# A change to a kernel

A Trainium2 kernel in raw Bass. Each change is traced through the code before it is run; then its result is given, and at the end why.

## The inputs

From the reference program:

~~~python
D_MODEL = 1024
BATCH = 1
SEQ = 256
DEPTH = 1
DEC_BATCH = 8
DEC_SEQ = 8
PAST_LEN = 2048
PAGE_SIZE = 128
D_MIX = D_MODEL
CONV_W = D_MIX // 2
CONV_GROUPS = 8
CONV_K = 3
LRU_W = D_MIX - CONV_W
LRU_HEADS = 8
LRU_HEAD_DIM = LRU_W // LRU_HEADS
LRU_CONV_K = 4
LRU_C = 8.0
N_EXPERTS = 32
TOP_K = 4
D_FF = D_MODEL
SWIGLU_LIMIT = 7.0
SWIGLU_ALPHA = 1.702
MOE_BLOCK = 128
LN_EPS = 1e-5
RMS_EPS = 1e-6
DEEPNORM_ALPHA = (2.0 * DEPTH) ** 0.25
DEEPNORM_BETA = (8.0 * DEPTH) ** -0.25
IN_COLS = 3 * CONV_W + 2 * LRU_W
kernel_name = "hybrid_conv_rglru_moe_decoder_step"
~~~

The reference program's inputs, by name, type and shape:

~~~text
x_prompt: float32 [1, 256, 1024]
x_sample: float32 [8, 8, 1024]
state_conv_a: float32 [1, 8, 2, 512]
state_conv_b: float32 [1, 8, 3, 512]
state_lru_h: float32 [1, 8, 512]
w_in: float32 [1, 1024, 2560]
conv_a_w: float32 [1, 3, 512]
conv_b_w: float32 [1, 4, 512]
conv_b_b: float32 [1, 512]
lru_wa: float32 [1, 8, 64, 64]
lru_ba: float32 [1, 512]
lru_wi: float32 [1, 8, 64, 64]
lru_bi: float32 [1, 512]
lru_lambda: float32 [1, 512]
gn_a: float32 [1, 512]
gn_b: float32 [1, 512]
w_out: float32 [1, 1024, 1024]
ln1_g: float32 [1, 1024]
ln1_b: float32 [1, 1024]
router_w: float32 [1, 1024, 32]
router_b: float32 [1, 32]
exp_w_gate: float32 [1, 32, 1024, 1024]
exp_b_gate: float32 [1, 32, 1024]
exp_w_up: float32 [1, 32, 1024, 1024]
exp_b_up: float32 [1, 32, 1024]
exp_w_down: float32 [1, 32, 1024, 1024]
exp_b_down: float32 [1, 32, 1024]
ln2_g: float32 [1, 1024]
ln2_b: float32 [1, 1024]
~~~

## The kernel

This version passes the check below. Parts that the changes do not touch are left out, as marked.

~~~python
import math
from contextlib import ExitStack
import concourse.bass as bass
from concourse import mybir
P = 128
D = 1024
CH = D // P
SEQ = 256
NB, DS = 8, 8
T = SEQ + NB * DS
TILES = [(0, 128), (128, 128), (256, 64)]
CW = 512
CT = CW // P
HIST = 3
SEG = HIST + DS
S0 = HIST + SEQ
FW = S0 + NB * SEG
OW = FW - HIST
NE, TOPK = 32, 4
UT = 64
MAXU = NE + T * TOPK // UT
TABW = MAXU + 2
HALF = D // 2
SLOTW = 4 * D
NSLOT = 6
ALPHA = 2.0 ** 0.25
LIMIT, SWISH = 7.0, 1.702
LN_EPS, RMS_EPS = 1e-5, 1e-6
LRU_C = 8.0
GELU_A, GELU_B = 0.044715, math.sqrt(2.0 / math.pi)
ROW_WA, ROW_WB, ROW_CB, ROW_BA, ROW_BI, ROW_LAM, ROW_GA, ROW_GB = 0, 3, 7, 8, 9, 10, 11, 12
ROW_SA, ROW_SB, ROW_H0, ROWS = 13, 29, 53, 61
OUT_PA, OUT_PB, OUT_PH, OUT_SA, OUT_SB, OUT_SH, OUTS = 0, 2, 5, 6, 22, 46, 54
IN_GROUPS = [(3, 3), (4, 4), (2, 5), (0, 3), (1, 4)]
LRU_BANKS = [(4, 5), (6, 1), (0, 0)]
CONV_BANKS = [(2, 3), (4, 5), (0, 0)]
LOGIT_BANKS = [1, 7, 3]
SUM_BANKS = [(5, 6), (7, 4), (2, 2)]
SUM_ORDER = (0, 1, 2)
PRIOR = [0, 0, 0, 3, 2, 2]
FIRST_BANKS = (4, 5, 6, 7)
NORM_ORDER = (0, 2, 1)
def hybrid_layer(nc, a):
    fp32, bf16 = mybir.dt.float32, mybir.dt.bfloat16
    i32, u32 = mybir.dt.int32, mybir.dt.uint32
    ALU, ACT, AX = mybir.AluOpType, mybir.ActivationFunctionType, mybir.AxisListType
    with ExitStack() as ctx:
        def sb(name, shape, dt=fp32):
            return ctx.enter_context(nc.sbuf_tensor(name, shape, dt))
        def sem(name):
            return ctx.enter_context(nc.semaphore(name))
# ... lines 52 to 80 left out
        AREA = 15600
        area = sb("area", [P, AREA])
        at = [0]
        def carve(parts, *dims):
            n = math.prod(dims)
            v = area[0:parts, at[0]:at[0] + n]
            at[0] += n
            assert at[0] <= AREA, at[0]
            return v if len(dims) == 1 else v.rearrange("p (a b) -> p a b", b=dims[1])
        xl_pad = carve(P, CT, FW)
        cv_pad = carve(P, CT, FW)
# ... lines 92 to 150 left out
        bank = [ctx.enter_context(nc.psum_tensor(f"bank{i}", [P, 512], fp32)) for i in range(8)]
        S = {n: sem(n) for n in (
# ... lines 153 to 159 left out
            "x1t_psum x1t_act part_psum part_ok logit_psum top_ok exp_ok chosen_ok rank_psum "
            "expert_col_ok expert_psum tab_ok bias_in bias_split gu_bias_used down_bias_in gates_T_psum gates_T_ok "
            "hi_ok low_zero parts_ok "
            "sel_ok "
            "gate_done gate_free up_done up_free sig_done glu_ok hid_ok "
            "member_ok gathered rows_ok xu_psum xu_ok hu_psum hu_ok y_done y_ok "
            "gated_ok spread_psum spread_ok combined total_ok "
            "ln2_centred ln2_var ln2_rstd ln2_norm out_dma dve_step act_step pool_step").split()}
        slot_loaded = [sem(f"slot_loaded{i}") for i in range(NSLOT)]
# ... lines 169 to 177 left out
        def slot_src(s, e):
            m = experts[s // 2]
            rows = m[e, (s % 2) * HALF:(s % 2 + 1) * HALF, :] if isinstance(e, int) else \
                m[bass.ds(e, 1), (s % 2) * HALF:(s % 2 + 1) * HALF, :].rearrange("o k n -> (o k) n")
            return rows.rearrange("(p c) n -> p (c n)", p=P)
        def slot(s):
            return ring[:, s, :].rearrange("p (c n) -> p c n", n=D)
        def sample_cols(v_, j):
            w_ = v_[:, j, S0:OW]
            return bass.AP(tensor=w_.tensor, offset=w_.offset, ap=[w_.ap[0], (SEG, NB), (1, DS)])
        @block.sync
        def _(sp):
            for t, (t0, n) in enumerate(TILES):
                src = a["x_prompt"][0, t0:t0 + n, :] if t < 2 else a["x_sample"].rearrange("b s d -> (b s) d")
                sp.dma_start(x[0:n, t, :], src).then_inc(x_in[t], 16)
            for i, (g, s) in enumerate(IN_GROUPS[:3]):
                group = ring[:, s, :].rearrange("p (c n) -> p c n", n=CW)
                if i == 0:
                    for c in range(CH):
                        sp.dma_start(group[:, c, :], w_in_v[:, c, g * CW:(g + 1) * CW])\
                            .then_inc(first_rows[c] if c < CH - 1 else slot_loaded[s], 16)
                    continue
                if i == 1:
# ... lines 201 to 240 left out
            def expert_load(e, before):
                used = sp.value_load(units_through[0:1, before], min_val=1, max_val=MAXU)
                for s in range(NSLOT):
                    sp.wait_ge(half_used[s // 2] if s % 2 == 0 else S[product_done[s // 2]], used)
                    sp.dma_start(ring[:, s, :], slot_src(s, e)).then_inc(slot_loaded[s], 16)
            expert_load(1, slice(0, 1))
            with sp.Fori(2, NE) as e:
                expert_load(e, bass.ds(e - 1, 1))
            for t in (1, 0, 2):
                t0, n = TILES[t]
                sp.wait_ge(ln2_ok[t], 1)
                dst = a["y_prompt"][0, t0:t0 + n, :] if t < 2 else a["y_sample"].rearrange("b s d -> (b s) d")
                sp.dma_start(dst, total[0:n, t, :]).then_inc(S["out_dma"], 16)
            sp.wait_ge(S["out_dma"], 48)
            sp.wait_ge(S["states_dma"], 96)
        @block.gpsimd
        def _(pool):
            g = nc.gpsimd
            step = [0]
            def settle(ins):
                step[0] += 1
                ins.then_inc(S["pool_step"], 1)
                pool.wait_ge(S["pool_step"], step[0])
# ... lines 264 to 274 left out
            g.tensor_copy(iota_s[:, :], iota_i[:, 0:UT]).then_inc(S["consts_ok"], 1)
            g.tensor_scalar(unit_steps[:, :], iota_i[:, 1:T // UT], UT, None, ALU.mult).then_inc(S["consts_ok"], 1)
            pool.wait_ge(S["consts_ok"], 5)
            settle(g.iota(iota_i[:, 0:TABW], pattern=[[UT, TABW]], base=1, channel_multiplier=0))
# ... lines 279 to 291 left out
            def put(col, n, src):
                return g.tensor_copy(states[:, :, col:col + n], src)
            def put_samples(j, col, n, src, first_col):
                return g.tensor_copy(
                    states[:, j, col:col + n * NB].rearrange("p (b k) -> p b k", k=n),
                    src.rearrange("p (b s) -> p b s", s=SEG)[:, :, first_col:first_col + n])
# ... lines 298 to 319 left out
        def _(act):
            s_ = nc.scalar
            step = [0]
            def settle(ins):
                step[0] += 1
                ins.then_inc(S["act_step"], 1)
                act.wait_ge(S["act_step"], step[0])
# ... lines 327 to 336 left out
            for t in range(3):
                act.wait_ge(S["xt_psum"], t + 1)
                if t < 2:
                    s_.copy(xT[:, 4:8, t * P:(t + 1) * P], bank[2 * t + 1][:, :].rearrange("p (c n) -> p c n", c=4))\
                        .then_inc(S["xt_act"], 1)
                else:
                    s_.copy(xT[:, 4:8, 2 * P:T], bank[5][:, 0:256].rearrange("p (c n) -> p c n", c=4))\
                        .then_inc(S["xt_act"], 1)
# ... lines 345 to 356 left out
            def gate_sigmoids(j):
                act.wait_ge(S["gates_psum"], j + 1)
                s_.activation(decay[:, j, :], bank[4][:, 0:OW], ACT.Sigmoid, bias=chan[:, j, ROW_BA:ROW_BA + 1])
                s_.activation(drive[:, j, :], bank[5][:, 0:OW], ACT.Sigmoid, bias=chan[:, j, ROW_BI:ROW_BI + 1])\
                    .then_inc(S["sig_ok"], 1)
# ... lines 362 to 395 left out
            def send_states():
                    act.wait_ge(S["states_psum"], 1)
                    s_.copy(states_out, bank[6][0:OUTS, :]).then_inc(S["states_sb"], 1)
                    act.wait_ge(S["states_sb"], 1)
                    for name, col, n in (("prompt_conv_a", OUT_PA, 2), ("prompt_conv_b", OUT_PB, 3),
                                         ("prompt_lru_h", OUT_PH, 1),
                                         ("sample_conv_a", OUT_SA, 16), ("sample_conv_b", OUT_SB, 24),
                                         ("sample_lru_h", OUT_SH, 8)):
                        dst = a[name][0]
                        if "conv" in name:
                            dst = dst.rearrange("b k c -> (b k) c")
                        act.dma_start(dst, states_out[col:col + n, :]).then_inc(S["states_dma"], 16)
            def x1t(t):
                act.wait_ge(S["x1t_psum"], NORM_ORDER.index(t) + 1)
                if t < 2:
                    for h_ in range(2):
                        last = s_.copy(xT[:, 4 * h_:4 * h_ + 4, t * P:(t + 1) * P],
                                       bank[((2, 3), (4, 5))[t][h_]][:, :].rearrange("p (c n) -> p c n", c=4))
                else:
                    last = s_.copy(xT[:, :, 2 * P:T], bank[0][:, :].rearrange("p (c n) -> p c n", c=CH))
                last.then_inc(S["x1t_act"], 1)
            def logit_parts(t):
                n = TILES[t][1]
                act.wait_ge(S["part_psum"], NORM_ORDER.index(t) + 1)
                if t < 2:
                    s_.copy(logit_part[:, t, :], bank[LOGIT_BANKS[t]][:, 0:n]).then_inc(S["part_ok"], 1)
                else:
                    s_.copy(logit_part[:, t, :].rearrange("p (a n) -> p a n", n=UT),
                            bank[LOGIT_BANKS[t]][:, 0:UT].unsqueeze(1).to_broadcast([P, 2, UT]))\
                        .then_inc(S["part_ok"], 1)
# ... lines 426 to 454 left out
            act.wait_ge(S["gates_T_psum"], 1)
            s_.copy(gates_T, bank[5][0:NE, 0:T]).then_inc(S["gates_T_ok"], 1)
            act.wait_ge(S["tab_ok"], 1)
            n_unit = act.value_load(units_through[0:1, NE - 1:NE], min_val=NE, max_val=MAXU)
            with act.Fori(0, n_unit) as u:
# ... lines 460 to 465 left out
                act.wait_ge(S["spread_psum"], u + 1)
                s_.copy(spread, bank[5][:, 0:T]).then_inc(S["spread_ok"], 1)
                act.wait_ge(S["xu_psum"], u + 2)
                s_.copy(xTu, bank[3][:, :]).then_inc(S["xu_ok"], 1)
                act.wait_ge(S["y_done"], u + 1)
                s_.copy(y_rows, bank[2][:, :]).then_inc(S["y_ok"], 1)
            for t, (t0, n) in enumerate(TILES):
                act.wait_ge(S["ln2_var"], t + 1)
# ... lines 474 to 479 left out
        def _(dve):
            v = nc.vector
            step = [0]
            def settle(ins):
                step[0] += 1
                ins.then_inc(S["dve_step"], 1)
                dve.wait_ge(S["dve_step"], step[0])
# ... lines 487 to 495 left out
            for t in range(3):
                dve.wait_ge(S["xt_psum"], t + 1)
                if t < 2:
                    v.tensor_copy(xT[:, 0:4, t * P:(t + 1) * P], bank[2 * t][:, :].rearrange("p (c n) -> p c n", c=4))\
                        .then_inc(S["xt_dve"], 1)
                else:
                    v.tensor_copy(xT[:, 0:4, 2 * P:T], bank[4][:, 0:256].rearrange("p (c n) -> p c n", c=4))\
                        .then_inc(S["xt_dve"], 1)
# ... lines 504 to 510 left out
            dve.wait_ge(S["lam_exp"], 1)
            v.tensor_scalar(w, q, 1.0, None, ALU.add).then_inc(S["lam_w"], 1)
            dve.wait_ge(S["lam_w"], 1)
            settle(v.tensor_scalar(d, w, -1.0, None, ALU.add))
            settle(v.tensor_scalar(rec, d, 1e-30, None, ALU.max))
            settle(v.reciprocal(rec, rec))
            settle(v.tensor_tensor(rec, rec, q, ALU.mult))
            settle(v.tensor_scalar(extra, d, 0.0, None, ALU.is_equal))
            settle(v.tensor_tensor(extra, extra, q, ALU.mult))
            dve.wait_ge(S["lam_ln"], 1)
# ... lines 521 to 523 left out
            settle(v.tensor_tensor(res, res, extra, ALU.add))
            v.tensor_scalar(lam8[:, 0, :], res, -LRU_C, None, ALU.mult)
            v.tensor_scalar(lam8[:, 1, :], res, LRU_C, None, ALU.mult).then_inc(S["lam_ok"], 1)
            dve.wait_ge(S["hist_ok"], CT)
            dve.wait_ge(S["pads_ok"], 1)
# ... lines 529 to 553 left out
            def masked_v(j):
                dve.wait_ge(S["proj_done"], 3 * CT + j + 1)
                v.tensor_tensor(cv_pad[:, j, HIST:S0], bank[j][:, 0:SEQ], gate_c[:, j, 0:SEQ], ALU.mult)\
                    .then_inc(S["cv_ok"], 1)
                v.tensor_tensor(cv_pad[:, j, S0:FW].rearrange("p (b s) -> p b s", s=SEG)[:, :, HIST:SEG],
                                bank[j][:, SEQ:T].rearrange("p (b s) -> p b s", s=DS),
                                gate_c[:, j, SEQ:T].rearrange("p (b s) -> p b s", s=DS), ALU.mult)\
                    .then_inc(S["cv_ok"], 1)
# ... lines 562 to 590 left out
            def conv_a_tile(j):
                dve.wait_ge(S["cv_ok"], 2 * (j + 1))
                settle(v.tensor_scalar(conv_a[:, j, :], cv_pad[:, j, 1:1 + OW], chan[:, j, ROW_WA:ROW_WA + 1],
                                       None, ALU.mult))
                for k in range(1, 3):
                    last = v.scalar_tensor_tensor(conv_a[:, j, :], cv_pad[:, j, 1 + k:1 + k + OW],
                                                  chan[:, j, ROW_WA + k:ROW_WA + k + 1], conv_a[:, j, :],
                                                  ALU.mult, ALU.add)
                    if k == 1:
                        settle(last)
                last.then_inc(S["conv_ok"], 1)
            def gated_a(j):
                dve.wait_ge(S["proj_done"], 4 * CT + j + 1)
                dve.wait_ge(S["gained_ok"], j + 1)
                for dst, conv, s in ((mixT[:, j, :], conv_gained, "bank_dve"),
                                     (plain_a[:, j, 0:T], conv_a, "plain_ok")):
                    v.tensor_tensor(dst[:, 0:SEQ], bank[j][:, 0:SEQ], conv[:, j, 0:SEQ], ALU.mult)
                    v.tensor_tensor(dst[:, SEQ:T].rearrange("p (b s) -> p b s", s=DS),
                                    bank[j][:, SEQ:T].rearrange("p (b s) -> p b s", s=DS), sample_cols(conv, j),
                                    ALU.mult).then_inc(S[s], 1)
            masked_v(2)
            masked_v(3)
            for j in range(CT):
                conv_a_tile(j)
            def inv_rms_in(col, s):
                for n, c0, c1 in ((P, col, col + 2), (UT, col + 2, col + 3)):
                    last = v.tensor_scalar(rms[0:n, c0:c1], bank[7][0:n, c0:c1], 1.0 / CW, RMS_EPS, ALU.mult, ALU.add)
                settle(last)
                v.reciprocal(rms[:, col:col + 2], rms[:, col:col + 2])
                v.reciprocal(rms[0:UT, col + 2:col + 3], rms[0:UT, col + 2:col + 3]).then_inc(S[s], 1)
            gated_a(0)
            gated_a(1)
            dve.wait_ge(S["rmsb_psum"], 1)
            inv_rms_in(0, "rmsb_in")
            gated_a(2)
            gated_a(3)
            dve.wait_ge(S["squared"], 1)
            v.reduce_sum(sq_sum[:, 1, :], sq.rearrange("p c t -> p t c"), AX.X).then_inc(S["sqa_ok"], 1)
            def add_product(t, banks, col, s):
                n = TILES[t][1]
                for h_ in range(2):
                    src = banks[h_][0:n, :] if t < 2 else banks[h_][UT * h_:UT * h_ + UT, :]
                    last = v.scalar_tensor_tensor(x[0:n, t, h_ * 512:(h_ + 1) * 512], src,
                                                  rms[0:n, col + t:col + t + 1],
                                                  x[0:n, t, h_ * 512:(h_ + 1) * 512], ALU.mult, ALU.add)
                last.then_inc(S[s], 1)
            dve.wait_ge(S["rmsb_ok"], 1)
            dve.wait_ge(S["x_scaled"], 1)
            for t in range(3):
                dve.wait_ge(S["lru_psum"], t + 1)
                add_product(t, [bank[i] for i in LRU_BANKS[t]], 0, "lru_left")
                if t == 0:
                    dve.wait_ge(S["rmsa_psum"], 1)
                    inv_rms_in(3, "rmsa_in")
            dve.wait_ge(S["rmsa_ok"], 1)
            def moments(src, t, n, s):
                v.bn_stats(stats[0:n, t, 0:6], src[0:n, t, 0:512])
                settle(v.bn_stats(stats[0:n, t, 6:12], src[0:n, t, 512:1024]))
                settle(v.bn_aggr(mean_var[0:n, t, :], stats[0:n, t, :].rearrange("p (a b) -> p a b", b=6)))
                settle(v.tensor_scalar(rstd[0:n, t:t + 1], mean_var[0:n, t, 1:2], LN_EPS, None, ALU.add))
                v.reciprocal(rstd[0:n, t:t + 1], rstd[0:n, t:t + 1]).then_inc(S[s], 1)
            def offset(t):
                v.scalar_tensor_tensor(shift[:, t:t + 1], mean_var[:, t, 0:1], -1.0, rstd[:, t:t + 1],
                                       ALU.mult, ALU.mult).then_inc(S["shift_ok"], 1)
            def affine(dst, t, n, centred, count, root, s, order):
                v.scalar_tensor_tensor(dst[0:n, t, :], dst[0:n, t, :], mean_var[0:n, t, 0:1], ln_g[0:n, :],
                                       ALU.subtract, ALU.mult).then_inc(S[centred], 1)
                dve.wait_ge(S[centred], count)
                dve.wait_ge(S[root], order.index(t) + 1)
                v.scalar_tensor_tensor(dst[0:n, t, :], dst[0:n, t, :], rstd[0:n, t:t + 1], ln_b[0:n, :],
                                       ALU.mult, ALU.add).then_inc(s, 1)
            dve.wait_ge(S["ln1_in"], 32)
            def residual(t):
                n, i = TILES[t][1], NORM_ORDER.index(t)
                dve.wait_ge(S["out_psum"], i + 1)
                dve.wait_ge(S["lru_left"], 3)
                add_product(t, [bank[i] for i in CONV_BANKS[t]], 3, "resid_ok")
                dve.wait_ge(S["resid_ok"], i + 1)
                moments(x, t, n, "var_ok")
            def best_experts(t):
                n = P
                dve.wait_ge(S["logit_psum"], NORM_ORDER.index(t) + 1)
                settle(v.tensor_tensor(logits[0:n, t, :], bank[LOGIT_BANKS[t]][0:n, 0:NE], router_b[0:n, :], ALU.add))
                settle(v.max(top_v[0:n, t, :], logits[0:n, t, :]))
                v.tensor_scalar(gsum[0:n, t:t + 1], top_v[0:n, t, 0:1], -1.0, None, ALU.mult).then_inc(S["top_ok"], 1)
                settle(v.max_index(top_i[0:n, t, :].bitcast(u32), top_v[0:n, t, :], logits[0:n, t, :]))
                settle(v.tensor_copy(top_f[0:n, t, :], top_i[0:n, t, 0:TOPK].bitcast(u32)))
                hot = onehot[0:n, t, :].rearrange("p (k e) -> p k e", e=NE)
                settle(v.tensor_tensor(hot, iota_e[0:n, :].unsqueeze(1).to_broadcast([n, TOPK, NE]),
                                       top_f[0:n, t, :].unsqueeze(2).to_broadcast([n, TOPK, NE]), ALU.is_equal))
                settle(v.reduce_sum(chosen_f[0:n, t, :], hot.rearrange("p k e -> p e k"), AX.X))
                v.tensor_copy(chosen[0:n, t, :], chosen_f[0:n, t, :]).then_inc(S["chosen_ok"], 1)
            def normed_gates(t):
                n = P
                dve.wait_ge(S["exp_ok"], NORM_ORDER.index(t) + 1)
                settle(v.reciprocal(gsum[0:n, 3 + t:4 + t], gsum[0:n, 3 + t:4 + t]))
                settle(v.tensor_scalar(gates[0:n, t, :], gates[0:n, t, :], gsum[0:n, 3 + t:4 + t], None, ALU.mult))
            residual(0)
            dve.wait_ge(S["states_ok"], 1)
            settle(v.memset(ends[:, 0:1], 0.0))
            dve.wait_ge(S["rstd_ok"], 1)
            offset(0)
            for i, t in enumerate(NORM_ORDER[1:]):
                residual(t)
                affine(x, t, TILES[t][1], "centred_ok", i + 1, "rstd_ok", x1_ok[t], NORM_ORDER)
            dve.wait_ge(S["router_in"], 32)
            for t in NORM_ORDER:
                best_experts(t)
            def members(dst, where, u):
                for t in range(3):
                    last = v.tensor_scalar(dst[:, t, :], iota_s[:, :], unit_base[:, u], where(t),
                                           ALU.add, ALU.is_equal)
                last.then_inc(S["member_ok"], 1)
            dve.wait_ge(S["rank_psum"], 1)
            rank = bank[6][:, 0:3 * NE].rearrange("p (t e) -> p t e", e=NE)
            settle(v.scalar_tensor_tensor(first_place[:, :], rank[:, :, 0], 1.0, chosen_f[:, :, 0], ALU.add, ALU.mult))
            members(first_member, lambda t: first_place[:, t:t + 1], slice(0, 1))
            counts = bank[6][:, 3 * NE:4 * NE]
            settle(v.tensor_tensor(more, counts.unsqueeze(2).to_broadcast([P, NE, T // UT - 1]),
                                   unit_steps[:, :].unsqueeze(1).to_broadcast([P, NE, T // UT - 1]), ALU.is_gt))
            settle(v.reduce_sum(n_more, more, AX.X))
            settle(v.tensor_tensor_scan(ends[:, 1:NE + 1], n_more, ones[:, 0:NE], 0.0, ALU.add, ALU.add))
            v.tensor_copy(units_through[:, :], ends[0:1, 1:NE + 1])
            v.tensor_scalar(last_unit[:, :], ends[0:1, NE:NE + 1], -1.0, None, ALU.add)
            v.tensor_scalar(ended, ends[:, 1:NE + 1], part_1[:, 0:1], None, ALU.is_lt)
            settle(v.scalar_tensor_tensor(pos, ends[:, 0:NE].unsqueeze(1).to_broadcast([P, 3, NE]), float(UT),
                                          rank, ALU.mult, ALU.add))
            v.reduce_sum(expert_col, ended, AX.X).then_inc(S["expert_col_ok"], 1)
            settle(v.scalar_tensor_tensor(place, pos, 1.0, chosen_f, ALU.add, ALU.mult))
            def gated_members(src, e):
                for t in range(3):
                    last = v.tensor_scalar(gated[:, t, :].rearrange("p (h s) -> p h s", h=2),
                                           src[:, t, :].unsqueeze(1).to_broadcast([P, 2, UT]),
                                           gate_of[:, t, e], None, ALU.mult)
                last.then_inc(S["gated_ok"], 1)
            for t in range(3):
                normed_gates(t)
            picks = picked.rearrange("p t (k e) -> p t k e", e=NE)
            settle(v.tensor_tensor(picks, onehot.rearrange("p t (k e) -> p t k e", e=NE),
                                   gates.unsqueeze(3).to_broadcast([P, 3, TOPK, NE]), ALU.mult))
            settle(v.reduce_sum(gate_of, picks.rearrange("p t k e -> p t e k"), AX.X))
            dve.wait_ge(S["member_ok"], 1)
            gated_members(first_member, slice(0, 1))
            dve.wait_ge(S["expert_psum"], 1)
            v.tensor_scalar(unit_expert[:, :], bank[7][0:1, 0:TABW], float(NE - 1), None, ALU.min)\
                .then_inc(S["tab_ok"], 1)
            dve.wait_ge(S["tab_ok"], 1)
            dve.wait_ge(S["scaled_ok"], 3)
            dve.sem_inc(S["gate_free"], 1)
            dve.wait_ge(S["gathered"], 1)
            v.memset(x_parts[UT:P, 7, :], 0.0).then_inc(S["low_zero"], 1)
            for t in range(2):
                dve.wait_ge(S["hi_ok"], t + 1)
                settle(v.tensor_tensor(x[:, t, :], x[:, t, :], x_parts[:, 3 * t, :], ALU.subtract))
                settle(v.tensor_copy(x_parts[:, 3 * t + 1, :], x[:, t, :]))
                v.tensor_tensor(x_parts[:, 3 * t + 2, :], x[:, t, :], x_parts[:, 3 * t + 1, :], ALU.subtract)\
                    .then_inc(S["parts_ok"], 1)
            dve.wait_ge(S["hi_ok"], 3)
            settle(v.tensor_tensor(x[0:UT, 2, :], x[0:UT, 2, :], x_parts[0:UT, 6, :], ALU.subtract))
            settle(v.tensor_copy(x_parts[0:UT, 7, :], x[0:UT, 2, :]))
            settle(v.tensor_copy(x_parts[UT:P, 6, :], x_parts[0:UT, 7, :]))
            v.tensor_tensor(x_parts[0:UT, 7, :], x[0:UT, 2, :], x_parts[0:UT, 7, :], ALU.subtract)\
                .then_inc(S["parts_ok"], 1)
            n_last = dve.value_load(last_unit[0:1, 0:1], min_val=NE - 1, max_val=MAXU - 1)
            def add_results(u, order, then=None):
                for i, t in enumerate(order):
                    n = TILES[t][1]
                    dve.wait_ge(S["combined"], u * 3 + (i + 1))
                    for h_ in range(2):
                        b = bank[SUM_BANKS[t][h_]]
                        src = b[0:n, :] if t < 2 else b[UT * h_:UT * h_ + UT, :]
                        cols = slice(h_ * HALF, (h_ + 1) * HALF)
                        last = v.tensor_tensor(total[0:n, t, cols], src, total[0:n, t, cols], ALU.add)
                    last.then_inc(S["total_ok"], 1)
                    if then:
                        dve.wait_ge(S["total_ok"], u * 3 + (i + 1))
                        then(t)
            def unit(u, next_expert, next_unit):
                dve.wait_ge(S["gate_done"], u + 1)
                v.tensor_scalar(g_min, bank[0][:, :], LIMIT, None, ALU.min).then_inc(S["gate_free"], 1)
                dve.wait_ge(S["gated_ok"], u + 1)
                members(member, lambda t: place[:, t, next_expert], next_unit)
                dve.wait_ge(S["sig_done"], u + 1)
                v.tensor_tensor(g_min, g_min, sig, ALU.mult).then_inc(S["glu_ok"], 1)
                dve.wait_ge(S["up_done"], u + 1)
                v.tensor_scalar(up_clip, bank[1][:, :], LIMIT, -LIMIT, ALU.min, ALU.max).then_inc(S["up_free"], 1)
                dve.wait_ge(S["up_free"], u + 1)
                dve.wait_ge(S["glu_ok"], u + 1)
                v.scalar_tensor_tensor(hid, up_clip, 1.0, g_min, ALU.add, ALU.mult).then_inc(S["hid_ok"], 1)
                dve.wait_ge(S["gu_bias_used"], u + 1)
                v.tensor_copy(bias_sel[:, :], four_ident[0:3 * NE, next_expert].to_broadcast([3 * NE, UT]))\
                    .then_inc(S["sel_ok"], 1)
                dve.wait_ge(S["spread_psum"], u + 1)
                dve.wait_ge(S["member_ok"], u + 2)
                gated_members(member, next_expert)
            add_results(0, SUM_ORDER)
            second = dve.value_load(unit_expert[0:1, 1:2], min_val=0, max_val=NE - 1)
            unit(0, bass.ds(second, 1), slice(1, 2))
            with dve.Fori(0, n_last) as before:
                e = dve.value_load(unit_expert[0:1, bass.ds(before + 2, 1)], min_val=0, max_val=NE - 1)
                add_results(before + 1, SUM_ORDER)
                unit(before + 1, bass.ds(e, 1), bass.ds(before + 2, 1))
            dve.wait_ge(S["ln2_in"], 32)
            def second_norm(t):
                moments(total, t, TILES[t][1], "ln2_var")
                if t == 0:
                    dve.wait_ge(S["ln2_rstd"], 1)
                    offset(0)
                else:
                    affine(total, t, TILES[t][1], "ln2_centred", t, "ln2_rstd", ln2_ok[t], (0, 1, 2))
            add_results(n_last + 1, (0, 1, 2), then=second_norm)
        @block.tensor
        def _(pe):
            mm = nc.tensor.matmul
            pe.wait_ge(S["ident_ok"], 1)
            for t, (t0, n) in enumerate(TILES):
                pe.wait_ge(x_in[t], 16)
                for c in range(CH):
                    b, col = 2 * t + c // 4, (c % 4) * n
                    last = nc.tensor.transpose(bank[b][:, col:col + n], x[0:n, t, c * P:(c + 1) * P],
                                               ident[0:n, 0:n])
                last.then_inc(S["xt_psum"], 1)
            pe.wait_ge(S["xt_dve"], 3)
            pe.wait_ge(S["xt_act"], 3)
            def by_channel():
                pe.wait_ge(S["params_in"], 16 * 11)
                for j in range(CT):
                    last = nc.tensor.transpose(bank[3][:, j * 64:j * 64 + ROWS], params[:, j * P:(j + 1) * P],
                                               ident[0:ROWS, 0:ROWS])
                last.then_inc(S["chan_psum"], 1)
            def gate_products(j):
                pe.wait_ge(S["xc_ok"], j + 1)
                if j:
                    pe.wait_ge(S["sig_ok"], j)
                mm(bank[4][:, 0:OW], wa_bd[:, j, :], xc[:, j, :], start=True, stop=True)
                mm(bank[5][:, 0:OW], wi_bd[:, j, :], xc[:, j, :], start=True, stop=True)\
                    .then_inc(S["gates_psum"], 1)
            def sum_squares(col, ok, s):
                pe.wait_ge(S[ok], 1)
                for t, (t0, n) in enumerate(TILES):
                    last = mm(bank[7][0:n, col + t:col + t + 1], sq_sum[:, col // 3, t0:t0 + n], ones[:, 0:1],
                              start=True, stop=True)
                last.then_inc(S[s], 1)
            seen = [0] * NSLOT
            first_slot = IN_GROUPS[0][1]
            seen[first_slot] = 1
            w = ring[:, first_slot, :].rearrange("p (c n) -> p c n", n=CW)
            for c in range(CH):
                pe.wait_ge(first_rows[c] if c < CH - 1 else slot_loaded[first_slot], 16)
                for j in range(CT):
                    last = mm(bank[FIRST_BANKS[j]][:, 0:T], w[:, c, j * P:(j + 1) * P], xT[:, c, :],
                              start=c == 0, stop=c == CH - 1)
                    if c == CH - 1:
                        last.then_inc(S["proj_done"], 1)
                if c == 3:
                    by_channel()
            freed = {2: ("gl_ok", 1), 3: ("c_ok", 1), 4: ("cv_ok", 2)}
            for gi, (g, s) in enumerate(IN_GROUPS):
                if gi == 0:
                    continue
                seen[s] += 1
                w = ring[:, s, :].rearrange("p (c n) -> p c n", n=CW)
                for j in range(CT):
                    if j == 0:
                        pe.wait_ge(slot_loaded[s], 16 * seen[s])
                    if gi == 1 and j == 3:
                        pe.wait_ge(S["chan_ok"], 1)
                    if gi > 1:
                        name, per = freed[gi]
                        pe.wait_ge(S[name], per * (j + 1))
                    for c in range(CH):
                        last = mm(bank[j][:, 0:T], w[:, c, j * P:(j + 1) * P], xT[:, c, :],
                                  start=c == 0, stop=c == CH - 1)
                    last.then_inc(S["proj_done"], 1)
                    if gi == 2:
                        if j == 0:
                            pe.wait_ge(S["gatew_in"], 64)
                        gate_products(j)
                    if gi == 4 and j == 1:
                        pe.wait_ge(S["consts_ok"], 6)
                        sum_squares(0, "sqb_ok", "rmsb_psum")
            def out_product(t, banks, grp, s):
                t0, n = TILES[t]
                sides = [(h_, c) for h_ in range(2) for c in range(CT)] if t < 2 else \
                    [(h_, c) for c in range(CT) for h_ in range(2)]
                for h_, c in sides:
                    out = bank[banks[h_]][0:n, :] if t < 2 else bank[banks[h_]][UT * h_:UT * h_ + UT, :]
                    last = mm(out, mixT[:, grp * CT + c, t0:t0 + n], slot(s)[:, c, h_ * 512:(h_ + 1) * 512],
                              start=c == 0, stop=c == CT - 1, skip_group_check=t == 2)
                return last
            pe.wait_ge(S["yb_ok"], 1)
            pe.wait_ge(slot_loaded[5], 32)
            pe.wait_ge(S["sig_ok"], CT)
            for t in range(3):
                if t:
                    pe.wait_ge(S["bank_dve"], CT)
                    pe.wait_ge(S["plain_ok"], CT)
                if t == 1:
                    sum_squares(3, "sqa_ok", "rmsa_psum")
                out_product(t, LRU_BANKS[t], 1, 5).then_inc(S["lru_psum"], 1)
            pe.wait_ge(slot_loaded[3], 48)
            for i, t in enumerate(NORM_ORDER):
                if i:
                    pe.wait_ge(S["lru_left"], 3)
                out_product(t, CONV_BANKS[t], 0, 3).then_inc(S["out_psum"], 1)
            def states_rows():
                pe.wait_ge(S["states_ok"], 1)
                for j in range(CT):
                    last = nc.tensor.transpose(bank[6][0:OUTS, j * P:(j + 1) * P], states[:, j, 0:OUTS],
                                               ident[:, :])
                last.then_inc(S["states_psum"], 1)
            pe.wait_ge(S["router_in"], 32)
            pe.wait_ge(S["four_ok"], 1)
            def x1t(t):
                t0, n = TILES[t]
                pe.wait_ge(x1_ok[t], 1)
                for c in range(CH):
                    b, col = ((2, 4)[t] + c // 4, (c % 4) * P) if t < 2 else (0, c * n)
                    last = nc.tensor.transpose(bank[b][:, col:col + n], x[0:n, t, c * P:(c + 1) * P],
                                               ident[0:n, 0:n])
                last.then_inc(S["x1t_psum"], 1)
            def router(t):
                t0, n = TILES[t]
                pe.wait_ge(S["x1t_act"], NORM_ORDER.index(t) + 1)
                for c in range(CH):
                    j = c % 4
                    last = mm(bank[LOGIT_BANKS[t]][j * NE:(j + 1) * NE, 0:n], router_w[:, c, :], xT[:, c, t0:t0 + n],
                              start=c < 4, stop=c >= 4, tile_position=(0, j * NE), skip_group_check=True)
                last.then_inc(S["part_psum"], 1)
            def logit_sum(t):
                pe.wait_ge(S["part_ok"], NORM_ORDER.index(t) + 1)
                mm(bank[LOGIT_BANKS[t]][:, 0:NE], logit_part[:, t, :], four_ident[:, :], start=True, stop=True)\
                    .then_inc(S["logit_psum"], 1)
            first, second, third = NORM_ORDER
            x1t(first)
            router(first)
            x1t(second)
            logit_sum(first)
            router(second)
            logit_sum(second)
            states_rows()
            x1t(third)
            router(third)
            logit_sum(third)
            pe.wait_ge(S["states_sb"], 1)
            pe.wait_ge(S["chosen_ok"], 3)
            for t, (t0, n) in enumerate(TILES):
                for t2 in range(t):
                    mm(bank[6][:, t * NE:(t + 1) * NE], ones_bf[:, :], chosen[:, t2, :],
                       start=t2 == 0, stop=False)
                before_it = earlier_bf[:, :] if t < 2 else earlier_twice[:, :, :].rearrange("p a n -> p (a n)")
                mm(bank[6][:, t * NE:(t + 1) * NE], before_it, chosen[0:n, t, :],
                   start=t == 0, stop=True)
            for t, (t0, n) in enumerate(TILES):
                last = mm(bank[6][:, 3 * NE:4 * NE], ones_bf[0:n, :], chosen[0:n, t, :],
                          start=t == 0, stop=t == 2)
            last.then_inc(S["rank_psum"], 1)
            def gather():
                for k in range(8):
                    for side in range(2):
                        last = mm(bank[3][side * UT:(side + 1) * UT, :], member[:, k // 3, :],
                                  x_parts[:, k, side * HALF:(side + 1) * HALF], start=k == 0, stop=k == 7,
                                  skip_group_check=True)
                last.then_inc(S["gathered"], 1)
            def first_gather():
                for t, (t0, n) in enumerate(TILES):
                    for side in range(2):
                        last = mm(bank[3][side * UT:(side + 1) * UT, :], first_member[0:n, t, :],
                                  x[0:n, t, side * HALF:(side + 1) * HALF], start=t == 0, stop=t == 2,
                                  skip_group_check=True)
                last.then_inc(S["gathered"], 1)
            def transposed(b, src, s):
                for c in range(4):
                    last = nc.tensor.transpose(bank[b][:, c * P:(c + 1) * P],
                                               src.rearrange("p (k c) -> p c k", c=4)[:, c, :], ident[:, :])
                last.then_inc(S[s], 1)
            pe.wait_ge(S["member_ok"], 1)
            first_gather()
            pe.wait_ge(S["expert_col_ok"], 1)
            mm(bank[7][0:1, 0:TABW], expert_col[0:TABW, :], ident[0:TABW, 0:TABW], start=True, stop=True)\
                .then_inc(S["expert_psum"], 1)
            pe.wait_ge(S["rows_ok"], 1)
            transposed(3, x_rows, "xu_psum")
            pe.wait_ge(S["gated_ok"], 1)
            for t, (t0, n) in enumerate(TILES):
                last = nc.tensor.transpose(bank[5][0:NE, t0:t0 + n], gate_of[0:n, t, :], ident[0:n, 0:n])
            last.then_inc(S["gates_T_psum"], 1)
            pe.wait_ge(S["tab_ok"], 1)
            n_last = pe.value_load(last_unit[0:1, 0:1], min_val=NE - 1, max_val=MAXU - 1)
            def product(b, m, left, s, e, between=None):
                for hf in range(2):
                    pe.wait_ge(slot_loaded[2 * m + hf], e * 16 + 16 * (PRIOR[2 * m + hf] + 1))
                    w = slot(2 * m + hf)
                    for c in range(4):
                        lhsT = left[:, c * P + hf * UT:c * P + hf * UT + UT]
                        end = hf == 1 and c == 3
                        for side in range(2):
                            last = mm(bank[b][side * UT:(side + 1) * UT, :], lhsT,
                                      w[:, c, side * HALF:(side + 1) * HALF],
                                      start=m == 2 and hf == 0 and c == 0, stop=end, skip_group_check=True)
                    if hf == 0:
                        last.then_inc(half_used[m], 1)
                        if between:
                            between()
                last.then_inc(S[s], 1)
            def biased(b, m):
                for side in range(2):
                    last = mm(bank[b][side * UT:(side + 1) * UT, :], bias_sel[:, :],
                              bias_parts[:, m, side * HALF:(side + 1) * HALF], start=True, stop=False, skip_group_check=True)
                return last
            def gated_biases():
                pe.wait_ge(S["down_bias_in"], 16)
                pe.wait_ge(S["gates_T_ok"], 1)
                for t in SUM_ORDER:
                    t0, n = TILES[t]
                    for h_ in range(2):
                        b = bank[SUM_BANKS[t][h_]]
                        last = mm(b[0:n, :] if t < 2 else b[UT * h_:UT * h_ + UT, :], gates_T[:, t0:t0 + n],
                                  down_bias[:, 2 * h_:2 * h_ + 2, :], start=True, stop=True, skip_group_check=True)
                    last.then_inc(S["combined"], 1)
            def combine(u, order):
                pe.wait_ge(S["spread_ok"], u + 1)
                pe.wait_ge(S["y_ok"], u + 1)
                for t in order:
                    t0, n = TILES[t]
                    for h_ in range(2):
                        b = bank[SUM_BANKS[t][h_]]
                        last = mm(b[0:n, :] if t < 2 else b[UT * h_:UT * h_ + UT, :],
                                  spread[UT * h_:UT * h_ + UT, t0:t0 + n], y_rows[UT * h_:UT * h_ + UT, :],
                                  start=True, stop=True, skip_group_check=True)
                    last.then_inc(S["combined"], 1)
            def unit(u, e, results):
                pe.wait_ge(S["xu_ok"], u + 1)
                pe.wait_ge(S["sel_ok"], u + 1)
                pe.wait_ge(S["gate_free"], u + 1)
                biased(0, 0)
                product(0, 0, xTu, "gate_done", e, between=results)
                biased(1, 1).then_inc(S["gu_bias_used"], 1)
                product(1, 1, xTu, "up_done", e)
                pe.wait_ge(S["parts_ok"], 3)
                pe.wait_ge(S["low_zero"], 1)
                pe.wait_ge(S["member_ok"], u + 2)
                gather()
                pe.wait_ge(S["total_ok"], u * 3 + 3)
                pe.wait_ge(S["gated_ok"], u + 1)
                for t, (t0, n) in enumerate(TILES):
                    last = nc.tensor.transpose(bank[5][:, t0:t0 + n], gated[0:n, t, :], ident[0:n, 0:n])
                last.then_inc(S["spread_psum"], 1)
                pe.wait_ge(S["hid_ok"], u + 1)
                transposed(4, hid, "hu_psum")
                pe.wait_ge(S["rows_ok"], u + 2)
                transposed(3, x_rows, "xu_psum")
                pe.wait_ge(S["hu_ok"], u + 1)
                product(2, 2, hTu, "y_done", e)
            pe.wait_ge(S["bias_split"], 1)
            unit(0, 0, gated_biases)
            with pe.Fori(0, n_last) as before:
                e = pe.value_load(unit_expert[0:1, bass.ds(before + 1, 1)], min_val=0, max_val=NE - 1)
                unit(before + 1, e, lambda: combine(before, SUM_ORDER))
            combine(n_last, (0, 1, 2))
_INS = ["x_prompt", "x_sample", "state_conv_a", "state_conv_b", "state_lru_h", "w_in", "conv_a_w", "conv_b_w",
        "conv_b_b", "lru_wa", "lru_ba", "lru_wi", "lru_bi", "lru_lambda", "gn_a", "gn_b", "w_out", "ln1_g", "ln1_b",
        "router_w", "router_b", "exp_w_gate", "exp_b_gate", "exp_w_up", "exp_b_up", "exp_w_down", "exp_b_down",
        "ln2_g", "ln2_b"]
_OUTS = [("y_prompt", (1, SEQ, D)), ("y_sample", (NB, DS, D)), ("prompt_conv_a", (1, 1, 2, CW)),
         ("prompt_conv_b", (1, 1, 3, CW)), ("prompt_lru_h", (1, 1, CW)), ("sample_conv_a", (1, NB, 2, CW)),
         ("sample_conv_b", (1, NB, 3, CW)), ("sample_lru_h", (1, NB, CW))]
def kernel(**inputs):
    import numpy as np
    import concourse.bacc as bacc
    from concourse.bass_utils import run_bass_kernel_spmd
    nc = bacc.Bacc("TRN2", target_bir_lowering=False, num_devices=1)
    arrays, args = {}, {}
    for name in _INS:
        v = np.ascontiguousarray(inputs[name])
        arrays[f"in_{name}"] = v
        args[name] = nc.dram_tensor(f"in_{name}", v.shape, mybir.dt.from_np(v.dtype), kind="ExternalInput").ap()
    for name, shape in _OUTS:
        args[name] = nc.dram_tensor(f"out_{name}", shape, mybir.dt.float32, kind="ExternalOutput").ap()
    hybrid_layer(nc, args)
    r = run_bass_kernel_spmd(nc, [arrays], core_ids=[0])
    return tuple(r.results[0][f"out_{name}"] for name, _ in _OUTS)
~~~

## The check

Each version is built for the chip and then run in the instruction-level simulator with its race detector on. The run must end, and the outputs must be finite and agree with the reference within bounds. A version can fail by a data race, a semaphore race, a deadlock, NaN or inf, wrong values, a read of memory that it has not written, or a refusal by the build. The simulator fills memory that was never written with NaN and refuses most reads of bytes that still belong to an earlier tile. The race detector takes semaphore waits and drains, with what follows from them, as order. Queue order serves between TensorE's matmuls and transposes, except in the row-tile case below; on another engine it does not order a compute instruction's write after an earlier compute instruction's read, whatever the distance. It also counts as data races, when nothing orders them, two engines on one PSUM bank and 32-partition quadrant, reads included; two matmuls from different row tiles of one tiling mode into one bank and quadrant; and two Pool instructions in which different Q7 cores both read or both write the same 16 partitions, the cores being counted from each operand's start partition. A wait on an engine's compute instruction covers its earlier compute instructions. Most reads of SBUF or PSUM bytes last written under another tensor's name are refused, padding included.

## Change 1, to the kernel above

~~~diff
--- before.py
+++ after.py
@@ -783,9 +783,9 @@
                 dve.wait_ge(S["spread_psum"], u + 1)
                 dve.wait_ge(S["member_ok"], u + 2)
                 gated_members(member, next_expert)
-            add_results(0, SUM_ORDER)
             second = dve.value_load(unit_expert[0:1, 1:2], min_val=0, max_val=NE - 1)
             unit(0, bass.ds(second, 1), slice(1, 2))
+            add_results(0, SUM_ORDER)
             with dve.Fori(0, n_last) as before:
                 e = dve.value_load(unit_expert[0:1, bass.ds(before + 2, 1)], min_val=0, max_val=NE - 1)
                 add_results(before + 1, SUM_ORDER)
@@ -1001,8 +1001,11 @@
             def gated_biases():
                 pe.wait_ge(S["down_bias_in"], 16)
                 pe.wait_ge(S["gates_T_ok"], 1)
+                pe.wait_ge(S["spread_ok"], 1)
                 for t in SUM_ORDER:
                     t0, n = TILES[t]
+                    if t == 2:
+                        pe.wait_ge(S["y_ok"], 1)
                     for h_ in range(2):
                         b = bank[SUM_BANKS[t][h_]]
                         last = mm(b[0:n, :] if t < 2 else b[UT * h_:UT * h_ + UT, :], gates_T[:, t0:t0 + n],
@@ -1031,7 +1034,10 @@
                 pe.wait_ge(S["low_zero"], 1)
                 pe.wait_ge(S["member_ok"], u + 2)
                 gather()
-                pe.wait_ge(S["total_ok"], u * 3 + 3)
+                if results:
+                    pe.wait_ge(S["total_ok"], u * 3 + 3)
+                else:
+                    pe.wait_ge(S["gates_T_ok"], 1)
                 pe.wait_ge(S["gated_ok"], u + 1)
                 for t, (t0, n) in enumerate(TILES):
                     last = nc.tensor.transpose(bank[5][:, t0:t0 + n], gated[0:n, t, :], ident[0:n, 0:n])
@@ -1043,7 +1049,8 @@
                 pe.wait_ge(S["hu_ok"], u + 1)
                 product(2, 2, hTu, "y_done", e)
             pe.wait_ge(S["bias_split"], 1)
-            unit(0, 0, gated_biases)
+            unit(0, 0, None)
+            gated_biases()
             with pe.Fori(0, n_last) as before:
                 e = pe.value_load(unit_expert[0:1, bass.ds(before + 1, 1)], min_val=0, max_val=NE - 1)
                 unit(before + 1, e, lambda: combine(before, SUM_ORDER))
~~~

### Trace

1. Hunks in order.
 - DVE: `add_results(0, SUM_ORDER)` moves from before the value_load and `unit(0, ...)` to after them. It touches banks 5,6,7,4,2, `total`, `combined` and `total_ok`.
 - PE `gated_biases`: adds waits `spread_ok`>=1, and `y_ok`>=1 before t=2.
 - PE `unit`: the `total_ok` wait stays only when `results` is set; otherwise `gates_T_ok`>=1 is waited on.
 - PE: unit 0 gets no between-callback, and `gated_biases()` runs after it.

2. Does unit 0 still start and end? `product(0, 0, xTu, "gate_done", e, between=None)` skips the callback by `if between`. `gate_free`>=1 comes from `dve.sem_inc(S["gate_free"], 1)`. DVE `unit(0)` waits `gate_done`>=1, `up_done`>=1 and `spread_psum`>=1, all from PE unit 0. None needs `combined`. PE in turn waits `member_ok`>=2, `gated_ok`>=1 and `hid_ok`>=1, which DVE now reaches without `add_results(0)`. No cycle appears in the printed lines. The hidden scalar lines 460-465 cannot be judged.

3. Bank 5 in unit 0: is it clear for the spread transposes? Its previous content is the gate transpose, read by ScalarE in `s_.copy(gates_T, bank[5][0:NE, 0:T])`, which increments `gates_T_ok`. The replacement wait `pe.wait_ge(S["gates_T_ok"], 1)` covers exactly that reader.

4. Are the five banks free when `gated_biases` writes them?
 - Bank 5: ScalarE copies the spread and increments `spread_ok`, and the new wait orders that.
 - Bank 6: the rank readers on DVE precede `tab_ok`, which itself follows many settled steps; PE waited on it.
 - Bank 7: read by the `tab_ok` instruction, also waited on.
 - Bank 4: the hidden transposes are followed by `pe.wait_ge(S["hu_ok"], u + 1)` before product 2; the reader is in a left-out part.
 - Bank 2: `s_.copy(y_rows, bank[2][:, :])` increments `y_ok`, waited before t=2.
 The bias writes therefore look protected. `combined` reaches 3.

5. DVE after unit 0: `add_results(0)` waits `combined`>=1, 2, 3, reads banks (5,6), (7,4), (2,2), and increments `total_ok` to 3. Who on PE waits for those reads before overwriting? Formerly unit 0 had `total_ok`>=3 before its spread transposes, hence also before unit 1. That wait is now gone in unit 0.

6. PE first loop trip, before=0 (`n_last` is at least 31, so the loop runs). Unit 1 waits:
 - `xu_ok`>=2: the ScalarE copy following unit 0's x transposes.
 - `sel_ok`>=2: if the first increment lies in setup, the second is the `bias_sel` copy in DVE `unit(0)`, before `add_results(0)`.
 - `gate_free`>=2: the sem_inc plus the `g_min` clamp of DVE `unit(0)`, also earlier.
 Then come biased(0,0), `slot_loaded[0]`, 8 matmuls into bank 0, and `between()`, which is `combine(0, SUM_ORDER)`.

7. `combine(0)` waits `spread_ok`>=1 and `y_ok`>=1. Both were already satisfied inside `gated_biases`. It then issues matmuls with start=True into bank 5, 6, 7, 4, 2. The next `total_ok` wait is `u * 3 + 3` = 6 for u=1, and it stands after `gather()`, later in unit 1. Does the slot load imply DVE progress? SP waits on `half_used` and product semaphores and reads `units_through`, all independent of `add_results(0)`. ScalarE's printed waits up to `y_ok`=1 depend on PE's `y_done`, not on `total_ok`. So nothing orders the DVE read of bank 5 in `add_results(0)` before PE's write of bank 5, and likewise for the other four. The Trainium skill's PSUM page says two engines on one bank and quadrant must be kept apart by semaphore, as the hardware does not arbitrate.

8. Middle trip, before=1: unit 1's wait `total_ok`>=6 precedes unit 2's `combine(1)`, so later trips are ordered. Last: `combine(n_last)` follows unit n_last's `total_ok` wait of 3*n_last+3. Only the first handover is open.

9. Secondary effect on `total`: DVE `add_results(1)` reads what `add_results(0)` wrote. Earlier, its wait `combined`>=4 implied PE had seen `total_ok`>=3. Now `combined`=4 comes from `combine(0)`, which saw no `total_ok`. With `then=None` DVE itself does not wait either. The VectorE page says a same-engine read after write needs a semaphore, so this is a second unordered pair, reached later.

10. Are the `combined` waits a semaphore race? All increments come from PE matmuls in order, so no different increment can meet a lower wait out of turn; the values read could be wrong, however, if `combine(0)` overtakes.

11. Weighing: the build should be fine, and neither a deadlock nor an unwritten read appears. The missing order between `add_results(0)` on banks 5,6,7,4,2 and `combine(0)` exists on every schedule. The forecast is a data race on PSUM, first at bank 5 or whichever of its successors the detector meets, with wrong values only a further consequence.

Verdict before the run: it fails with a data race (chance of passing: 4 in 100).

### Result

The version failed with a data race.

~~~text
PsumBankConflict: PSUM bank conflict (core 0): PE WRITE(bank5) and the earlier DVE READ(bank5) both use PSUM bank 5, partitions 0-31, and nothing orders them: the earlier instruction is DVE instruction #223 and engine PE is only synchronized with DVE instructions through #219.
Prior Instruction I-906 : DVE TensorTensor wait:S[combined]>=1 out=[dt.float32@area_set:[[15600, 128], [1, 512]]] in=[dt.float32@bank5_set:[[512, 128], [1, 512]], dt.float32@area_set:[[15600, 128], [1, 512]]] op=AluOpType.add 
Current Instruction I-1636 :  PE Matmult wait:S[y_ok]>=R[PE_tmp_1600] out=[dt.float32@bank5_set:[[512, 128], [1, 512]]] in=[dt.float32@area_set+9491:[[15600, 64], [1, 512]], dt.float32@area_set+5167:[[15600, 64], [1, 128]]] start_tensor_calc=True stop_tensor_calc=True tile_size=(64, 128) tile_position=(0, 0) 
~~~

## Trying a fix

Step 7 found it: I-1636 is `combine(0)` writing bank 5; I-906, DVE #223, is `add_results(0)` reading it; PE is synchronized only through #219. PE needs `total_ok`>=3 before the loop, which covers all five banks and, through `combined`>=4, step 9's `total` pair.

~~~diff
--- before.py
+++ after.py
@@ -1052,4 +1052,5 @@
             unit(0, 0, None)
             gated_biases()
+            pe.wait_ge(S["total_ok"], 3)
             with pe.Fori(0, n_last) as before:
                 e = pe.value_load(unit_expert[0:1, bass.ds(before + 1, 1)], min_val=0, max_val=NE - 1)
~~~

The third `total_ok` increment follows every read in `add_results(0)`, so `combine(0)` comes after them. No deadlock should arise: DVE `unit(0)` and `add_results(0)` need only PE work issued before the new wait. The fourth increment needs `combined`>=4, which PE raises after the wait, so the count is safe. A second fault hidden behind bank 5, in left-out lines, remains possible but unlikely. Chance of passing: 91 in 100.

The patched version passed the check.

The run confirms the cure: with `total_ok`>=3 awaited before the loop, no check fires; the patched version was not run on a chip. The biases still follow unit 0, as the change wanted. Given up is the overlap of `add_results(0, SUM_ORDER)` with the two matmuls of `biased(0, 0)` and the first 8 product matmuls of unit 1, which touch only bank 0. A wait for `total_ok`>=3 in `combine`, before its first write, would keep that overlap.

## Why change 1 failed

The rule that decides is on the Trainium skill's PSUM page: two engines on one bank and quadrant need a semaphore between them. Before the change, unit 0's own wait for `total_ok`>=3 stood ahead of its spread transposes, and so ahead of `combine(0, SUM_ORDER)`. By that page a chip would be harmed if the accesses overlap, through a collision error and wrong reads; overwriting early would also lose the bias terms.

The trace in hindsight. Step 7 decided it, with step 5 naming the lost wait; steps 6 and 8 hold in their counts.

Step 9's pair, the read of `total` in `add_results(1)` after its write in `add_results(0)`, is in the failing code, but the message does not report it. The patched version orders it. On a chip the harm is doubtful: the VectorE page says one intervening DVE op removed the stale read, and five stand between these two.

Step 2 left the hidden ScalarE lines open; the failing run reached `combine(0)`, and the patched version ran to its end. Step 4's bank 4 reader and step 6's first `sel_ok` increment also rest on left-out lines.

To carry over. When a consumer is moved later and its completion wait is dropped from the producer's first iteration, find the producer's next write to the same PSUM banks and quadrants and check that a wait, or a chain of waits, still orders it after the consumer's reads, especially at the handover into the loop.
